# A change to a kernel

A Trainium2 kernel in Tile. Each change is traced through the code before it is run; then its result is given, and at the end why.

## The inputs

From the reference program:

~~~python
D_MODEL = 1024
BATCH = 1
SEQ = 256
DEPTH = 1
GRID_W = 64
D_MIX = D_MODEL
HEAD_DIM = 64
N_Q_HEADS = 8
N_KV_HEADS = 2
GQA_GROUP = N_Q_HEADS // N_KV_HEADS
ATTN_W = N_Q_HEADS * HEAD_DIM
KV_W = N_KV_HEADS * HEAD_DIM
LRU_W = D_MIX - ATTN_W
LRU_BLOCKS = 8
LRU_BW = LRU_W // LRU_BLOCKS
LRU_C = 8.0
CONV_W = 4
CONV_PAD_L = 2
ROPE_THETA = 10000.0
ROPE_HALF = HEAD_DIM // 2
Q_BLOCK = 128
N_EXPERTS = 32
TOP_K = 4
D_FF = D_MODEL
SWIGLU_ALPHA = 1.702
SWIGLU_LIMIT = 7.0
MOE_BLOCK = 256
NORM_EPS = 1e-5
IN_W = ATTN_W + 2 * KV_W + 2 * LRU_W
kernel_name = 'hybrid_attn_rglru_moe_encoder'
_drawn_inputs = setup_inputs
def setup_inputs(seed: int = 0) -> dict:
    key = jax.random.key(seed)
    ks = jax.random.split(key, 32)
    f32 = jnp.float32
    L = DEPTH
    def nrm(k, shape, fan_in):
        return jax.random.normal(k, shape, f32) * (fan_in ** -0.5)
    def gain(k, shape):
        return 1.0 + 0.05 * jax.random.normal(k, shape, f32)
    def bias(k, shape, s=0.01):
        return s * jax.random.normal(k, shape, f32)
    u = jax.random.uniform(ks[10], (L, 2, LRU_W), f32, minval=0.9, maxval=0.999)
    sgm = u ** (1.0 / LRU_C)
    lru_lam = jnp.log(sgm) - jnp.log1p(-sgm)
    return {
        'x': jax.random.normal(ks[0], (BATCH, SEQ, D_MODEL), f32),
        'norm1_g': gain(ks[1], (L, D_MODEL)),
        'w_in': nrm(ks[2], (L, D_MODEL, IN_W), D_MODEL),
        'q_norm_g': gain(ks[3], (L, HEAD_DIM)),
        'k_norm_g': gain(ks[4], (L, HEAD_DIM)),
        'conv_w': nrm(ks[5], (L, CONV_W, LRU_W), CONV_W),
        'conv_b': bias(ks[6], (L, LRU_W)),
        'lru_wa': nrm(ks[7], (L, 2, LRU_BLOCKS, LRU_BW, LRU_BW), LRU_BW),
        'lru_ba': bias(ks[8], (L, 2, LRU_W), 0.1),
        'lru_wi': nrm(ks[9], (L, 2, LRU_BLOCKS, LRU_BW, LRU_BW), LRU_BW),
        'lru_bi': bias(ks[11], (L, 2, LRU_W), 0.1),
        'lru_lam': lru_lam,
        'attn_out_g': gain(ks[12], (L, ATTN_W)),
        'lru_out_g': gain(ks[13], (L, LRU_W)),
        'w_out': nrm(ks[14], (L, D_MIX, D_MODEL), D_MIX),
        'norm2_g': gain(ks[15], (L, D_MODEL)),
        'w_router': nrm(ks[16], (L, D_MODEL, N_EXPERTS), D_MODEL),
        'b_router': bias(ks[17], (L, N_EXPERTS)),
        'w_gate': nrm(ks[18], (L, N_EXPERTS, D_MODEL, D_FF), D_MODEL),
        'b_gate': bias(ks[19], (L, N_EXPERTS, D_FF)),
        'w_up': nrm(ks[20], (L, N_EXPERTS, D_MODEL, D_FF), D_MODEL),
        'b_up': bias(ks[21], (L, N_EXPERTS, D_FF)),
        'w_down': nrm(ks[22], (L, N_EXPERTS, D_FF, D_MODEL), D_FF),
        'b_down': bias(ks[23], (L, N_EXPERTS, D_MODEL)),
        'final_g': gain(ks[24], (D_MODEL,)),
    }
def setup_inputs(seed=0):
    import zlib
    import numpy as np
    out = dict(_drawn_inputs(seed))
    spreads = {}
    factors = {'b_gate': 8.0, 'b_up': 23.963, 'b_down': 8.0}
    for name, (base, spread) in spreads.items():
        noise = np.random.default_rng([zlib.crc32(name.encode()), seed]).standard_normal(out[name].shape)
        drawn = base * np.exp(spread * noise) if base else spread * noise
        out[name] = __import__('jax').numpy.asarray(drawn.astype(out[name].dtype))
    for name, factor in factors.items():
        out[name] = (out[name] * factor).astype(out[name].dtype)
    return out
~~~

## The kernel

This version passes the check below. Parts that the changes do not touch are left out, as marked.

~~~python
import math
from contextlib import ExitStack
import numpy as np
import concourse.bass as bass
import concourse.tile as tile
from concourse import mybir
from concourse.masks import make_identity
F32 = mybir.dt.float32
BF = mybir.dt.bfloat16
I32 = mybir.dt.int32
F32R = mybir.dt.float32r
AF = mybir.ActivationFunctionType
OP = mybir.AluOpType
# ... lines 14 to 16 left out
D = 1024
T = 256
NT = T // 128
KC = D // 128
# ... lines 21 to 24 left out
LC = LW // 128
E = 32
# ... lines 27 to 29 left out
GRID_W = 64
# ... lines 31 to 33 left out
def rope_table():
# ... lines 35 to 37 left out
    pos = np.stack([tok // GRID_W, tok % GRID_W], 1).astype(np.float32)
    ang = (pos[:, :, None] * inv[None, None, :].astype(np.float32)).astype(np.float32)
# ... lines 40 to 45 left out
def packs(a):
# ... lines 47 to 51 left out
    wr = np.asarray(a["w_router"])[0].reshape(KC, 128, E).transpose(1, 0, 2).reshape(128, -1)
    br = np.broadcast_to(np.asarray(a["b_router"]).reshape(1, E), (128, E))
    return {"pack_a": np.ascontiguousarray(cols),
            "pack_b": np.ascontiguousarray(np.concatenate([rope] + heads + lru, 1)),
            "pack_c": np.ascontiguousarray(np.concatenate([wr, br], 1))}
def bc(ap, shape):
    return ap.to_broadcast(shape)
def body(ctx, tc, A, out):
    nc = tc.nc
# ... lines 61 to 66 stand in the diff
    prm = cst.tile([128, NCOL], F32, name="prm")
    nc.sync.dma_start(prm, A["pack_a"])
    x1 = cst.tile([128, NT, D], F32, name="x1")
    x_d = A["x"][0].rearrange("(t p) d -> p t d", p=128)
    for t in range(NT):
        nc.sync.dma_start(x1[:, t, :], x_d[:, t, :])
    w_in_d = A["w_in"][0].rearrange("(k p) n -> p k n", p=128)
    wi = {}
    def load_w_in(i, parts=1):
        wi[i] = slot([128, KC, 256])
        n = KC // parts
        for j in range(parts):
# ... lines 79 to 87 stand in the diff
    make_identity(nc, ident)
    eps = cst.tile([128, 1], F32, name="eps")
# ... lines 90 to 102 stand in the diff
                        base=0, channel_multiplier=-1)
        G.iota(iota, pattern=[[1, 256]], base=1, channel_multiplier=0, allow_small_or_imprecise_dtypes=True)
        G.tensor_tensor(e4, ident[0:96, 0:32], ident[0:96, 32:64], OP.add)
        G.tensor_tensor(emask, e4, ident[0:96, 64:96], OP.add)
        G.tensor_tensor(wr, wr, bc(pcols("norm2_g", KC)[:, :, None], [128, KC, E]), OP.mult)
    pos = cst.tile([128, NT, E], F32, name="pos")
    gates = cst.tile([128, NT, E], F32, name="gates")
    cnti = cst.tile([1, E], I32, name="cnti")
# ... lines 111 to 114 left out
    def rsqrt(pool, ss, n, scale, eps):
        v = pool.tile([128, n], F32, name=f"rs_v{n}")
        y = pool.tile([128, n], F32, name=f"rs_y{n}", bufs=4 if n < 20 else 1)
        q = pool.tile([128, n], F32, name=f"rs_q{n}")
        V.tensor_scalar(v, ss, scale, eps, op0=OP.mult, op1=OP.add)
        yi = y.bitcast(I32)
        V.tensor_scalar(yi, v.bitcast(I32), 1, None, op0=OP.logical_shift_right)
# ... lines 122 to 124 left out
            V.scalar_tensor_tensor(q, q, -0.5, v, op0=OP.mult, op1=OP.mult)
            V.scalar_tensor_tensor(y, q, 1.5, y, op0=OP.add, op1=OP.mult)
        return y
    w_out_d = A["w_out"][0].rearrange("(c k p) n -> c p k n", k=2, p=128)
    srcs = [A[n][0].rearrange("e (c k p) n -> e c p k n", k=2, p=128) for n in ("w_gate", "w_up", "w_down")]
    plan = [("o", 0, c) for c in (0, 1, 2, 3)] + [(m, e, c) for e in range(E) for m in range(3) for c in range(4)]
    loaded = {}
    def prefetch(n):
# ... lines 133 to 139 stand in the diff
            prefetch(1)
        return [loaded.pop((m, e, c)) for c in range(4)]
    gs = cst.tile([128, NT, 1], F32, name="gs")
    psum = {}
    g = locals()
    front(tc, ctx, A, g)
    experts(tc, A, out, g)
def front(tc, outer, A, g):
    nc = tc.nc
    V, S, G, PE = nc.vector, nc.scalar, nc.gpsimd, nc.tensor
    cst, slot, x1, wi = g["cst"], g["slot"], g["x1"], g["wi"]
    ident, ones = g["ident"], g["ones"]
    pcol, pcols, rsqrt = g["pcol"], g["pcols"], g["rsqrt"]
    prefetch, weights = g["prefetch"], g["weights"]
    load_w_in, A = g["load_w_in"], g["A"]
# ... lines 155 to 162 stand in the diff
            return pp.tile(shape, dt, name="ps", tag="ps")
        pw = ps([128, 128])
        for _ in range(14):
            PE.transpose(pw, ident, ident)
        pkb = fr.tile([128, 384 + 4 * LC * 64], F32, name="pkb")
        nc.sync.dma_start(pkb, A["pack_b"])
        rope = pkb[:, 0:256].rearrange("p (t c d) -> p t c d", t=NT, c=2)
        qkg = pkb[:, 256:384].rearrange("p (u d) -> p u d", u=2)
        wg = pkb[:, 384:].rearrange("p (k d c j) -> p k d c j", k=2, d=2, c=LC)
        load_w_in(2)
        load_w_in(0)
        ss1 = fr.tile([128, NT], F32, name="ss1")
        xT = slot([128, KC, T])
        xH = slot([128, KC, T], F32R)
        xL = slot([128, KC, T], F32R)
        S.activation(ss1, ones[:, 0:NT], AF.Square)
        lam = pcols("lru_lam", 8)
        cc = fr.tile([128, 8], F32, name="cc")
        cch = fr.tile([128, 8], F32, name="cch")
        e1 = fr.tile([128, 8], F32, name="e1")
        e2 = fr.tile([128, 8], F32, name="e2")
        e3 = fr.tile([128, 8], F32, name="e3")
        S.activation(e1, lam, AF.Abs)
        S.activation(e1, e1, AF.Exp, scale=-1.0)
        V.tensor_scalar(e2, e1, 2.0, None, op0=OP.add)
# ... lines 188 to 194 left out
        for t in range(NT):
            S.activation(scr[:, t, :], x1[:, t, :], AF.Square, accum_out=ss1[:, t:t + 1])
        xu = fr.tile([128, LC, 260], F32, name="xu", tag="xu")
        xc = fr.tile([128, LC, T], F32, name="xc", tag="xc")
        G.memset(xu[:, :, 0:2], 0.0)
        G.memset(xu[:, :, 258:260], 0.0)
        def x_trans(t):
            r = []
            for kg in range(2):
                p = ps([128, 4, 128])
                for k in range(4):
                    kk = kg * 4 + k
                    PE.transpose(p[:, k, :], x1[:, t, kk * 128:(kk + 1) * 128], ident)
# ... lines 208 to 211 left out
        for i, p in enumerate(px):
            t, kg = i // 2, i % 2
            qd = (slice(None), slice(kg * 4, kg * 4 + 4), slice(t * 128, (t + 1) * 128))
            V.tensor_tensor(xT[qd], p, bc(pcols("norm1_g", 4, kg * 4)[:, :, None], [128, 4, 128]), OP.mult)
            S.activation(xH[qd], xT[qd], AF.Copy)
            G.tensor_tensor(xL[qd], xT[qd], xH[qd].bitcast(F32), OP.subtract)
        rstd1 = rsqrt(fr, ss1, NT, 1.0 / D, 1e-5)
# ... lines 219 to 222 left out
        V.tensor_scalar(e2, lam, 0.0, 4.0, op0=OP.min, op1=OP.mult)
        V.tensor_tensor(cc, e3, e2, OP.add)
        V.tensor_scalar(cch, cc, 0.5, None, op0=OP.mult)
        hb = fr.tile([128, 16], F32, name="hb")
        V.tensor_scalar(hb, pcols("lru_ba", 16), 0.5, None, op0=OP.mult)
        rbc = fr.tile([128, T], F32, name="rbc")
        wh, wl = {}, {}
        def split_high(i, eng=None):
            wh[i] = slot([128, KC, 256], F32R)
            if eng is None:
                S.activation(wh[i], wi[i], AF.Copy)
            else:
                eng.tensor_copy(wh[i], wi[i])
        def split_low(i, eng):
            wl[i] = slot([128, KC, 256], F32R)
            eng.tensor_tensor(wl[i], wi[i], wh[i].bitcast(F32), OP.subtract)
        def proj_channel(i, h):
            p = ps([128, T])
            cs = slice(h * 128, (h + 1) * 128)
            if i not in wh:
                for k in range(KC):
                    PE.matmul(p, lhsT=wi[i][:, k, cs], rhs=xT[:, k, :], start=k == 0, stop=k == KC - 1)
# ... lines 245 to 248 left out
        def proj_high(p, i, h):
            cs = slice(h * 128, (h + 1) * 128)
            for k in range(KC):
                PE.matmul(p, lhsT=wh[i][:, k, cs], rhs=xH[:, k, :], start=k == 0, stop=False)
                PE.matmul(p, lhsT=wh[i][:, k, cs], rhs=xL[:, k, :], start=False, stop=False)
        def proj_low(p, i, h):
            cs = slice(h * 128, (h + 1) * 128)
            for k in range(KC):
                PE.matmul(p, lhsT=wl[i][:, k, cs], rhs=xH[:, k, :], start=False, stop=k == KC - 1)
        def conv_tap(c, p):
            V.tensor_tensor(xu[:, c, 2:2 + T], p, rbc, OP.mult)
            S.activation(xc[:, c, :], xu[:, c, 0:T], AF.Identity, scale=pcol("conv_w", c),
# ... lines 261 to 265 left out
        TH = slot([128, 2, LC, T])
        TI = slot([128, 2, LC, T])
        AA = slot([128, 2, LC, T])
        def gates_z(c, d):
            p = ps([128, 2, T])
            for kd_ in range(2):
                for n in range(2):
                    sl = slice(n * 64, n * 64 + 64)
                    PE.matmul(p[sl, kd_, :], lhsT=wg[sl, kd_, d, c, :], rhs=xc[sl, c, :], start=True, stop=True)
            return p
        def gates_act(c, d, p):
            j = d * LC + c
            S.activation(TH[:, d, c, :], p[:, 0, :], AF.Tanh, scale=0.5, bias=hb[:, j:j + 1])
            S.activation(TI[:, d, c, :], p[:, 1, :], AF.Tanh, scale=0.5, bias=hb[:, 8 + j:9 + j])
            S.activation(AA[:, d, c, :], TH[:, d, c, :], AF.Exp, scale=cc[:, j:j + 1], bias=cc[:, j:j + 1])
            S.activation(TH[:, d, c, :], TH[:, d, c, :], AF.Tanh, scale=cch[:, j:j + 1], bias=cch[:, j:j + 1])
        def gates_ti(c):
            V.scalar_tensor_tensor(TI[:, :, c, :], TI[:, :, c, :], 1.0, bc(xc[:, c:c + 1, :], [128, 2, T]),
                                   op0=OP.add, op1=OP.mult)
        p0 = proj_channel(3, 0)
        pb = ps([128, NT, 128])
        for t in range(NT):
            PE.matmul(pb[:, t, :], lhsT=bc(rstd1[:, t:t + 1], [128, 128]), rhs=ident, start=True, stop=True)
        split_high(4)
        split_low(4, G)
        S.activation(rbc, pb.rearrange("p a b -> p (a b)"), AF.Copy)
# ... lines 292 to 298 stand in the diff
        for c in range(2):
            proj_high(p23[c], 4, c)
        for c in range(2):
            proj_low(p23[c], 4, c)
        conv_tap(0, p0)
        conv_sum(0)
        split_high(2)
        split_low(2, G)
# ... lines 307 to 309 left out
        split_low(0, G)
# ... lines 311 to 318 left out
        tq = fr.tile([128, NT, 2, HD], F32, name="tq")
        G.tensor_scalar(qkg[:, 0, :], qkg[:, 0, :], HD ** -0.5, None, op0=OP.mult)
        for t in range(NT):
            G.tensor_tensor(tq[:, t], rope[:, t], bc(qkg[:, 0:1, :], [128, 2, HD]), OP.mult)
            G.tensor_tensor(rope[:, t], rope[:, t], bc(qkg[:, 1:2, :], [128, 2, HD]), OP.mult)
        tk = rope
        split_low(1, G)
        hq = slot([128, NT, 768])
        rr = scr[:, 0, 0:768].rearrange("p (u n) -> p u n", u=3)
        def proj_token(i):
            p = ps([128, NT, 256])
            for t in range(NT):
                ts = slice(t * 128, (t + 1) * 128)
                for k in range(KC):
                    PE.matmul(p[:, t, :], lhsT=xL[:, k, ts], rhs=wh[i][:, k, :], start=k == 0, stop=False)
                    PE.matmul(p[:, t, :], lhsT=xH[:, k, ts], rhs=wh[i][:, k, :], start=False, stop=False)
                for k in range(KC):
                    PE.matmul(p[:, t, :], lhsT=xH[:, k, ts], rhs=wl[i][:, k, :], start=False, stop=k == KC - 1)
            return p
        def head_ss(lo, n, dst):
            for t in range(NT):
                h = hq[:, t, lo:lo + n * HD]
                V.tensor_tensor(rr[:, 0, 0:n * HD], h, h, OP.mult)
                V.tensor_reduce(dst[:, t], rr[:, 0, 0:n * HD].rearrange("p (h d) -> p h d", d=HD),
# ... lines 343 to 349 left out
        for t in range(NT):
            S.activation(hq[:, t, 512:768], pkv[:, t, :], AF.Copy, scale=rstd1[:, t:t + 1])
        split_high(6)
        split_low(6, G)
# ... lines 354 to 357 left out
        ssk = fr.tile([128, NT, NKV], F32, name="ssk")
        ssq = fr.tile([128, NT, NH], F32, name="ssq")
        kd = fr.tile([128, NT, NKV, 2, HD], F32, name="kd", tag="kd")
        head_ss(512, NKV, ssk)
        rk = rsqrt(fr, ssk.rearrange("p a b -> p (a b)"), NT * NKV, 1.0 / HD, 1e-6)
        for t in range(NT):
            kh = hq[:, t, 512:640].rearrange("p (h d) -> p h d", d=HD)
            V.tensor_tensor(kh, kh, bc(rk[:, t * 2:t * 2 + 2, None], [128, 2, HD]), OP.mult)
            a, b = rr[:, 1, 0:128], rr[:, 2, 0:128]
            for x_, u in ((a, 0), (b, 1)):
                V.tensor_tensor(x_.rearrange("p (h d) -> p h d", d=HD), kh, bc(tk[:, t, u:u + 1, :], [128, 2, HD]),
# ... lines 369 to 380 left out
        def rope_q(i, eng, t0=None):
            lo = i * 256
            w = rp if i == 0 else rr[:, 1:3]
            for t in range(NT) if t0 is None else (t0,):
                src = hq[:, t, lo:lo + 256].rearrange("p (h d) -> p h d", d=HD)
                a, b = w[:, 0], w[:, 1]
                for x_, u in ((a, 0), (b, 1)):
                    eng.tensor_tensor(x_.rearrange("p (h d) -> p h d", d=HD), src,
                                      bc(tq[:, t, u:u + 1, :], [128, 4, HD]), OP.mult)
# ... lines 390 to 392 left out
                eng.tensor_tensor(o4[:, :, 0, :], a4[:, :, 0, :], b4[:, :, 1, :], OP.subtract)
                eng.tensor_tensor(o4[:, :, 1, :], a4[:, :, 1, :], b4[:, :, 0, :], OP.add)
        gg = slot([128, 2, LC, T])
# ... lines 396 to 399 left out
        def gate_gelu(h, eng):
            cs = slice(2 * h, 2 * h + 2)
            S.activation(gt[:, cs], gx[:, cs], AF.Square)
            eng.tensor_scalar(gt[:, cs], gt[:, cs], 0.044715, 1.0, op0=OP.mult, op1=OP.add)
            eng.tensor_tensor(gt[:, cs], gt[:, cs], gx[:, cs], OP.mult)
            S.activation(gt[:, cs], gt[:, cs], AF.Tanh, scale=math.sqrt(2.0 / math.pi))
        qT = fr.tile([128, 4, T], F32, name="qT", tag="xu")
        kT = fr.tile([128, NKV, T], F32, name="kT")
        def k_trans():
            p = ps([128, NKV, NT, 128])
            for v in range(NKV):
                for t in range(NT):
                    PE.transpose(p[:, v, t, :], kd[:, t, v].rearrange("p u d -> p (u d)"), ident)
            S.activation(kT.rearrange("p a b -> p (a b)"), p.rearrange("p v a b -> p (v a b)"), AF.Copy)
        def q_trans(t):
            p = ps([128, 4, 128])
            for j in range(4):
                PE.transpose(p[:, j, :], hq[:, t, j * 128:(j + 1) * 128], ident)
            S.activation(qT[:, :, t * 128:(t + 1) * 128], p, AF.Copy)
        at = pkb[:, 384:896].rearrange("p (c q) -> p c q", c=LC)
        mx = fr.tile([128, NT, 8], F32, name="mx")
        sm = fr.tile([128, NT, 8], F32, name="sm")
        ssa = fr.tile([128, NT], F32, name="ssa")
        mT = slot([128, KC, T])
        pso = {}
        def scores(t, v):
            pv = [ps([128, 2, T]) for _ in range(2)]
            for jj in range(2):
                for u in range(2):
                    sl = slice(u * 64, u * 64 + 64)
                    PE.matmul(pv[u][:, jj, :], lhsT=qT[sl, 2 * v + jj, t * 128:(t + 1) * 128],
                              rhs=kT[sl, v, :], start=True, stop=True)
            return pv
        def score_exp(t, v, pv):
            for u in range(2):
                V.tensor_reduce(mx[:, t, 4 * v + u:4 * v + u + 3:2], pv[u], axis=AX.X, op=OP.max)
            hs = slice(4 * v, 4 * v + 4)
            f = rq[:, t * 8 + 4 * v:t * 8 + 4 * v + 4]
            V.scalar_tensor_tensor(mx[:, t, hs], mx[:, t, hs], -1.0, f, op0=OP.mult, op1=OP.mult)
            pb = slot([128, 2, 4, T])
            for h in range(4):
                hh = 4 * v + h
                S.activation(pb[:, 0, h, :], pv[h % 2][:, h // 2, :], AF.Exp, scale=f[:, h:h + 1],
                             bias=mx[:, t, hh:hh + 1], accum_out=sm[:, t, hh:hh + 1])
            return pb
        def normalize(t, v, pb):
            hs = slice(4 * v, 4 * v + 4)
            V.reciprocal(sm[:, t, hs], sm[:, t, hs])
            if t == 1:
                G.tensor_tensor(pb[:, 0], pb[:, 0], bc(sm[:, t, hs, None], [128, 4, T]), OP.mult)
# ... lines 450 to 452 left out
        def p_trans(pb):
            pr = pb[:, 0]
            pT = pb[:, 1].rearrange("p h (kc q) -> p h kc q", kc=2)
            for hh in range(2):
                p = ps([128, 2, 2, 128])
                for h2 in range(2):
                    for kc in range(2):
                        PE.transpose(p[:, h2, kc, :], pr[:, hh * 2 + h2, kc * 128:(kc + 1) * 128], ident)
                S.activation(pT[:, 2 * hh:2 * hh + 2], p, AF.Copy)
        def attend(t, v, pb):
            if t not in pso:
                pso[t] = ps([128, 4, 128]) if t == 0 else pt_([128, 4, 128], "pu", 1)
# ... lines 465 to 472 left out
        def attend_end(t):
            po = pso[t]
            V.tensor_tensor(mT[:, 0:4, t * 128:(t + 1) * 128], po,
                            bc(pcols("attn_out_g", 4)[:, :, None], [128, 4, 128]), OP.mult)
            S.activation(at, po, AF.Square)
        def attend_sum():
            at1 = fr.tile([128, 128], F32, name="at1")
            V.tensor_reduce(at1, at.rearrange("p c q -> p q c"), axis=AX.X, op=OP.add)
            return at1
        def attend_ss(t, at1):
            p = ps([128, 1]) if t == 0 else pt_([128, 1], "pg", 1)
            PE.matmul(p, lhsT=at1, rhs=ones[:, 0:1], start=True, stop=True)
            V.tensor_copy(ssa[:, t:t + 1], p)
        bl = {}
        def bias_load(h):
            bl[h] = fr.tile([32, FF], F32, name="bl", tag=("xc", "xu")[h])
            nc.gpsimd.dma_start(bl[h], A[("b_gate", "b_up")[h]][0])
        def bias_split(h, i):
            b = bl[h]
            if i == 0:
                S.activation(b3[0:32, h], b, AF.Copy)
                G.tensor_tensor(b, b, b3[0:32, h], OP.subtract)
            elif i == 1:
                b2 = fr.tile([32, FF], BF, name="b2", tag="kd")
                S.activation(b2, b, AF.Copy)
                G.tensor_tensor(b, b, b2, OP.subtract)
                S.activation(b3[32:64, h], b2, AF.Copy)
            else:
                S.activation(b3[64:96, h], b, AF.Copy)
        def lru_mix(d):
# ... lines 503 to 505 left out
            else:
                G.tensor_tensor(TI[:, d], TI[:, d], TH[:, d], OP.mult)
                G.tensor_tensor(TH[:, d], AA[:, d], TI[:, d], OP.mult)
                G.tensor_tensor(TI[:, d], TI[:, d], TH[:, d], OP.add)
        def lru_scan(d):
            for c in range(LC):
                a, b, o = AA[:, d, c, :], TI[:, d, c, :], TH[:, d, c, :]
                if d == 1:
                    a, b, o = a[:, ::-1], b[:, ::-1], o[:, ::-1]
# ... lines 515 to 520 stand in the diff
        rope_q(0, G)
        k_trans()
        gates_ti(2)
        gates_ti(3)
        for d in range(2):
            S.activation(TH[:, d], TH[:, d], AF.Sqrt, scale=-1.0)
        S.activation(e1, e1, AF.Tanh)
        for t in range(NT):
            V.tensor_scalar(hq[:, t, 256:512], pq[1][:, t, :], rstd1[:, t:t + 1], None, op0=OP.mult)
            rope_ss(t)
            rope_q(1, V, t)
        rq = rsqrt(fr, ssq.rearrange("p a b -> p (a b)"), NT * NH, 1.0 / HD, 1e-6)
        pg0 = [proj_channel(5, c) for c in range(2)]
        q_trans(0)
        ps00, ps01 = scores(0, 0), scores(0, 1)
        lru_mix(1)
# ... lines 537 to 543 stand in the diff
        g["late_constants"]()
        normalize(0, 0, pb00)
        lru_mix(0)
        normalize(0, 1, pb01)
        lru_scan(0)
        lru_scan(1)
        G.tensor_tensor(TH[:, 0], TH[:, 0], TH[:, 1], OP.add)
        gate_evac(1, pg1)
        p_trans(pb00)
        p_trans(pb01)
        gate_gelu(1, V)
        ps10 = scores(1, 0)
# ... lines 556 to 561 stand in the diff
        at0 = attend_sum()
        V.scalar_tensor_tensor(gx, gt, 1.0, gx, op0=OP.add, op1=OP.mult)
# ... lines 564 to 575 stand in the diff
            for k in range(4):
                kk = half * 4 + k
                PE.matmul(p, lhsT=mT[:, kk, t * 128:(t + 1) * 128],
                          rhs=wo[kk // 2][:, kk % 2, d * 512:(d + 1) * 512], start=k == 0, stop=k == 3)
            return p
        def out_add(p, rs, t, d):
            xs = x1[:, t, d * 512:(d + 1) * 512]
            V.scalar_tensor_tensor(xs, p, rs, xs, op0=OP.mult, op1=OP.add)
        def rms(ss, n):
            S.activation(ss, ss, AF.Sqrt, scale=1.0 / n, bias=eps)
            V.reciprocal(ss, ss)
        ss2 = fr.tile([128, NT, 2], F32, name="ss2")
        pa0 = [out_proj(ps([128, 512]), 0, 0, d) for d in range(2)]
# ... lines 589 to 593 left out
        pl0 = [out_proj(ps([128, 512]), 1, 0, d) for d in range(2)]
        pl_ = ps([128, NT])
        for t in range(NT):
            PE.matmul(pl_[:, t:t + 1], lhsT=gs1[:, t * 128:(t + 1) * 128], rhs=ones[:, 0:1], start=True, stop=True)
# ... lines 598 to 602 left out
        def x2_sq(t, d):
            S.activation(pkb[:, 896:1408], x1[:, t, d * 512:(d + 1) * 512], AF.Square,
                         accum_out=ss2[:, t, d:d + 1])
        def x2_eps(t):
            V.tensor_scalar(ss2[:, t, 0:1], ss2[:, t, 0:1], 1.0 / D, 1e-5, op0=OP.mult, op1=OP.add)
# ... lines 608 to 613 left out
        pa_ = outer.enter_context(tc.tile_pool(name="pa", bufs=1, space=PSUM))
        pe_ = outer.enter_context(tc.tile_pool(name="pe", bufs=1, space=PSUM))
        def pt_(shape, tag="pt", bufs=2):
            return pe_.tile(shape, F32, name=tag, tag=tag, bufs=bufs)
        acc = [[pa_.tile([128, 512], F32, name=f"acc{t}{d}") for d in range(2)] for t in range(NT)]
        g["psum"].update(ps=pt_, acc=acc)
        def x2_trans(t, kg):
            p = pt_([128, 4, 128])
            for k in range(4):
                kk = kg * 4 + k
                PE.transpose(p[:, k, :], x1[:, t, kk * 128:(kk + 1) * 128], ident)
# ... lines 625 to 627 left out
        def x2_rstd(t):
            S.activation(rstd2[:, t], ss2[:, t, 1:2], AF.Sqrt, scale=1.0 / D, bias=ss2[:, t, 0:1])
            V.reciprocal(rstd2[:, t], rstd2[:, t])
        lg = fr.tile([128, NT, E], F32, name="lg")
        m8 = fr.tile([128, NT, 8], F32, name="m8")
        sel = fr.tile([128, NT, E], F32, name="sel")
        eq = fr.tile([128, NT, E], F32, name="eq")
        pre = fr.tile([128, NT, E], F32, name="pre")
        need = fr.tile([128, NT, 1], F32, name="need")
        def logits(t, kg):
            for k in range(4 * kg, 4 * kg + 4):
                PE.matmul(pl[:, t, :], lhsT=x2T[:, k, t * 128:(t + 1) * 128], rhs=wr[:, k, :],
                          start=k == 0, stop=k == KC - 1)
        def choose(t):
            V.scalar_tensor_tensor(lg[:, t], pl[:, t], rstd2[:, t], br, op0=OP.mult, op1=OP.add)
            V.max(out=m8[:, t], in_=lg[:, t])
            thr = bc(m8[:, t, TOPK - 1:TOPK], [128, E])
            V.tensor_tensor(sel[:, t], lg[:, t], thr, OP.is_gt)
            V.tensor_tensor(eq[:, t], lg[:, t], thr, OP.is_equal)
            V.tensor_reduce(need[:, t], sel[:, t], axis=AX.X, op=OP.add)
            V.tensor_tensor_scan(pre[:, t], ones[:, 0:E], eq[:, t], need[:, t], op0=OP.mult, op1=OP.add)
            V.scalar_tensor_tensor(eq[:, t], pre[:, t], float(TOPK), eq[:, t], op0=OP.is_le, op1=OP.mult)
            V.tensor_tensor(sel[:, t], sel[:, t], eq[:, t], OP.add)
        def open_acc(t, d):
            PE.matmul(acc[t][d], lhsT=ident, rhs=x1[:, t, d * 512:(d + 1) * 512], start=True, stop=False)
        pl1 = out_proj(acc[1][1], 1, 1, 0)
# ... lines 654 to 659 stand in the diff
        bias_split(0, 2)
        bias_split(1, 1)
        pl1 = out_proj(acc[1][0], 1, 1, 1)
        out_add(pl1, ssl[:, 1:2], 1, 1)
        attend_ss(1, at1)
        rms(ssa[:, 1:2], LW)
        x2T = slot([128, KC, T])
        for kg in range(2):
            x2_evac(x2_trans(0, kg), 0, kg)
        pa1 = out_proj(acc[0][1], 0, 1, 0)
# ... lines 670 to 673 left out
        pl = pt_([128, NT, E], "pg", 1)
# ... lines 675 to 677 left out
        pa1 = out_proj(acc[0][0], 0, 1, 1)
        px = x2_trans(1, 0)
        S.activation(x2T[:, 0:4, 128:256], px, AF.Copy)
# ... lines 681 to 688 left out
        pk = pt_([128, NT, E], "pu", 1)
        PE.matmul(pk[:, 0], lhsT=upper, rhs=sel[:, 0], start=True, stop=True)
        PE.matmul(pk[:, 1], lhsT=ones, rhs=sel[:, 0], start=True, stop=False)
# ... lines 692 to 694 left out
        PE.matmul(pk[:, 1], lhsT=upper, rhs=sel[:, 1], start=False, stop=True)
        pc = pt_([1, E])
        for t in range(NT):
            PE.matmul(pc, lhsT=ones[:, 0:1], rhs=sel[:, t], start=t == 0, stop=t == NT - 1)
        open_acc(0, 0)
        V.scalar_tensor_tensor(pos, pk, 1.0, sel, op0=OP.add, op1=OP.mult)
        V.tensor_copy(cnti, pc)
        nm = fr.tile([128, NT, 1], F32, name="nm")
        G.tensor_scalar(nm, m8[:, :, 0:1], -1.0, None, op0=OP.mult)
        for t in range(NT):
            S.activation(gates[:, t], lg[:, t], AF.Exp, bias=nm[:, t, :])
        G.tensor_tensor(gates, gates, sel, OP.mult)
def experts(tc, A, out, g):
# ... lines 708 to 742 stand in the diff
            p = ps([128, 4, 2, 64])
            for c in range(4):
                PE.transpose(p[:, c].rearrange("p a b -> p (a b)"), xr[:, c * 128:(c + 1) * 128], ident)
            V.tensor_tensor(dst.rearrange("p (h c) s -> p c h s", h=2), p, n2, OP.mult)
        def ffn1(w, xT, e, which, tag="pu"):
            p = ps([128, 512], tag, 1)
            for h in range(2):
                PE.matmul(p[h * 64:h * 64 + 64, :], lhsT=bc(emask[:, e:e + 1], [96, 64]),
                          rhs=b3[:, which, h * 512:(h + 1) * 512], start=True, stop=False)
            for k in range(KC):
                for h in range(2):
                    PE.matmul(p[h * 64:h * 64 + 64, :], lhsT=xT[:, k, :],
                              rhs=w[k // 2][:, k % 2, h * 512:(h + 1) * 512], start=False, stop=k == KC - 1)
            return p
        def act_gate(p, gp):
            sg = wk.tile([128, 512], F32, name="sg", tag="sg")
            V.tensor_scalar(gp, p, LIMIT, None, op0=OP.min)
            S.activation(sg, gp, AF.Sigmoid, scale=ALPHA)
            V.tensor_tensor(gp, gp, sg, OP.mult)
        def act_up(p, gp):
            u = wk.tile([128, 512], F32, name="sg", tag="sg")
            V.tensor_scalar(u, p, LIMIT, -LIMIT, op0=OP.min, op1=OP.max)
            V.scalar_tensor_tensor(gp, u, 1.0, gp, op0=OP.add, op1=OP.mult)
        def h_trans(h, hT):
            p = ps([128, 4, 128])
            for c in range(4):
                PE.transpose(p[:, c, :], h[:, c * 128:(c + 1) * 128], ident)
            S.activation(hT, p.rearrange("p a b -> p (a b)"), AF.Copy)
        def ffn2(w, hT, flip):
            p = ps([128, 512], "pu", 1)
            for j in range(KC):
                hf, c = j // 4, j % 4
                for q in range(2):
                    d = q ^ flip
                    PE.matmul(p[q * 64:q * 64 + 64, :], lhsT=hT[:, c * 128 + hf * 64:c * 128 + hf * 64 + 64],
                              rhs=w[j // 2][:, j % 2, d * 512:(d + 1) * 512], start=j == 0, stop=j == KC - 1)
            return p
        def overflow(cnt, fn, b=1):
            with tc.If(cnt > 64 * b, preferred_fallthrough_block=False):
# ... lines 782 to 794 stand in the diff
                    PE.transpose(p[:, t, d, :], gd[:, t, d].rearrange("p a b -> p (a b)"), ident)
            gT = wk.tile([128, NT, 2, 128], F32, name="gT")
            S.activation(gT, p, AF.Copy)
            return gT
        def add_b_down():
            bs = slot([E, D + T])
            bd, gts = bs[:, 0:D], bs[:, D:].rearrange("p (t q) -> p t q", t=NT)
            nc.gpsimd.dma_start(bd, A["b_down"][0])
            p = ps([E, NT, 128])
            for t in range(NT):
                PE.transpose(p[:, t, :], gates[:, t, :], ident)
            V.tensor_copy(gts, p)
            for t in range(NT):
                for d in range(2):
                    PE.matmul(acc[t][d], lhsT=gts[:, t, :], rhs=bd[:, d * 512:(d + 1) * 512], start=False, stop=False)
        st = {}
        gs = g["gs"]
        def gate_norm():
            V.tensor_reduce(gs, gates, axis=AX.X, op=OP.add)
            V.reciprocal(gs, gs)
            V.tensor_tensor(gates, gates, bc(gs, [128, NT, E]), OP.mult)
        def pair_scatter(gT, last):
# ... lines 817 to 863 stand in the diff
            pg = ffn1(wg, xT, e, 0, "pg")
            if not last:
# ... lines 866 to 877 stand in the diff
                gather_trans(xr, xT)
                overflow(cnt, ov_out(e, wd))
            else:
                overflow(cnt, ov_gate(e, wg))
                overflow(cnt, ov_up(e, wu))
            if e % 2 == 0 and e > 0:
# ... lines 884 to 915 stand in the diff
    with ExitStack() as ctx:
        body(ctx, tc, A, out)
def kernel(**inputs):
    import concourse.bacc as _bacc
    from concourse.bass_utils import run_bass_kernel_spmd as _run
    nc = _bacc.Bacc("TRN2", target_bir_lowering=False, num_devices=1)
    arrays, A = {}, {}
    src = {n: inputs[n] for n in _INS}
    src.update(packs(inputs))
    for name, a in src.items():
        a = np.ascontiguousarray(a)
        arrays[f"in_{name}_dram"] = a
        A[name] = nc.dram_tensor(f"in_{name}_dram", a.shape, mybir.dt.from_np(a.dtype), kind="ExternalInput").ap()
    out = nc.dram_tensor("out_0_dram", (1, T, D), F32, kind="ExternalOutput").ap()
    with tile.TileContext(nc) as tc:
        build(tc, A, out)
    r = _run(nc, [arrays], core_ids=[0])
    return r.results[0]["out_0_dram"]
~~~

## The check

Each version is built for the chip and then run in the instruction-level simulator with its race detector on. The run must end, and the outputs must be finite and agree with the reference within bounds. A version can fail by a data race, a semaphore race, a deadlock, NaN or inf, wrong values, a read of memory that it has not written, or a refusal by the build. The simulator fills memory that was never written with NaN and refuses most reads of bytes that still belong to an earlier tile. Tile gives a tile its slot at its first write; tiles of one tag take their slots in the order in which the code first writes them, while other ready work may be reordered; a deadlock over slots is found when the kernel is built.

## Change 1, to the kernel above

~~~diff
--- before.py
+++ after.py
@@ -61,6 +61,8 @@
     V, S, G, PE = nc.vector, nc.scalar, nc.gpsimd, nc.tensor
     ring = ctx.enter_context(tc.tile_pool(name="ring", bufs=RING))
     cst = ctx.enter_context(tc.tile_pool(name="cst", bufs=1))
+    fctx = ExitStack()
+    fr = fctx.enter_context(tc.tile_pool(name="fr", bufs=1))
     ctx.enter_context(tc.manual_schedule())
     def slot(shape, dt=F32):
         return ring.tile(shape, dt, name="w", tag="w")
@@ -79,9 +81,8 @@
             nc.sync.dma_start(wi[i][:, j * n:(j + 1) * n, :], w_in_d[:, j * n:(j + 1) * n, i * 256:(i + 1) * 256])
     load_w_in(3, 2)
     load_w_in(4)
-    wrb = cst.tile([128, KC + 1, E], F32, name="wrb")
+    wrb = fr.tile([128, KC + 1, E], F32, name="wrb")
     wr, br = wrb[:, 0:KC], wrb[:, KC]
-    fgrow = cst.tile([KC, 128], F32, name="fgrow")
     scr = slot([128, NT, D])
     b3 = cst.tile([96, 2, FF], BF, name="b3")
     ident = cst.tile([128, 128], F32, name="ident")
@@ -90,13 +91,13 @@
     V.memset(eps, 1e-5)
     magic = cst.tile([128, 20], I32, name="magic")
     V.memset(magic, 0x5F3759DF)
-    ones = cst.tile([128, 128], F32, name="ones")
+    ones = fr.tile([128, 128], F32, name="ones")
     V.memset(ones, 1.0)
-    upper = cst.tile([128, 128], F32, name="upper")
+    upper = fr.tile([128, 128], F32, name="upper")
     rstd2 = cst.tile([128, NT, 1], F32, name="rstd2")
     iota = cst.tile([128, 4, 64], F32, name="iota")
     emask = cst.tile([96, E], BF, name="emask")
-    e4 = cst.tile([96, E], F32, name="e4")
+    e4 = fr.tile([96, E], F32, name="e4")
     def late_constants():
         G.memset(upper, 1.0)
         G.affine_select(out=upper, in_=upper, pattern=[[1, 128]], compare_op=OP.is_gt, fill=0.0,
@@ -133,7 +134,11 @@
         for _ in range(n):
             m, e, c = plan.pop(0)
             s = slot([128, 2, D])
-            nc.sync.dma_start(s, w_out_d[c] if m == "o" else srcs[m][e, c])
+            if (m, e, c) == (2, E - 1, 3):
+                for k in range(2):
+                    nc.sync.dma_start(s[:, k], srcs[m][e, c][:, k])
+            else:
+                nc.sync.dma_start(s, w_out_d[c] if m == "o" else srcs[m][e, c])
             loaded[m, e, c] = s
     def weights(m, e):
         while (m, e, 3) not in loaded:
@@ -155,8 +160,8 @@
     scr, wr, br, b3 = g["scr"], g["wr"], g["br"], g["b3"]
     pos, gates, cnti, upper = g["pos"], g["gates"], g["cnti"], g["upper"]
     eps, rstd2 = g["eps"], g["rstd2"]
-    with ExitStack() as ctx:
-        fr = ctx.enter_context(tc.tile_pool(name="fr", bufs=1))
+    fr = g["fr"]
+    with g["fctx"] as ctx:
         pctx = ctx.enter_context(ExitStack())
         pp = pctx.enter_context(tc.tile_pool(name="pf", bufs=8, space=PSUM))
         def ps(shape, dt=F32):
@@ -292,7 +297,6 @@
         load_w_in(1)
         load_w_in(5)
         load_w_in(6)
-        nc.sync.dma_start(g["fgrow"], A["final_g"].rearrange("(n p) -> n p", p=128))
         nc.sync.dma_start(g["wrb"].rearrange("p a b -> p (a b)"), A["pack_c"])
         p1 = proj_channel(3, 1)
         p23 = [ps([128, T]) for _ in range(2)]
@@ -515,6 +519,7 @@
                 V.tensor_tensor_scan(o, a, b, 0.0, op0=OP.mult, op1=OP.add)
         prefetch(2)
         pq = [proj_token(0), proj_token(1)]
+        prefetch(3)
         for t in range(NT):
             V.tensor_scalar(hq[:, t, 0:256], pq[0][:, t, :], rstd1[:, t:t + 1], None, op0=OP.mult)
         head_ss(0, 4, ssq[:, :, 0:4])
@@ -537,7 +542,9 @@
         pb00 = score_exp(0, 0, ps00)
         pb01 = score_exp(0, 1, ps01)
         q_trans(1)
+        prefetch(2)
         pg1 = [proj_channel(6, c) for c in range(2)]
+        prefetch(2)
         gate_evac(0, pg0)
         gate_gelu(0, G)
         bias_load(0)
@@ -556,6 +563,7 @@
         attend(0, 0, pb00)
         attend(0, 1, pb01)
         ps11 = scores(1, 1)
+        prefetch(2)
         pb10 = score_exp(1, 0, ps10)
         attend_end(0)
         pb11 = score_exp(1, 1, ps11)
@@ -564,12 +572,14 @@
         V.scalar_tensor_tensor(gx, TH[:, 0], 0.25, gx, op0=OP.mult, op1=OP.mult)
         for c in range(LC):
             S.activation(mT[:, LC + c, :], gx[:, c, :], AF.Copy, scale=pcol("lru_out_g", c))
+        prefetch(3)
         S.activation(gt, gx, AF.Square)
         normalize(1, 0, pb10)
         normalize(1, 1, pb11)
         bias_load(1)
         gs1 = fr.tile([128, T], F32, name="gs1")
         V.tensor_reduce(gs1, gt.rearrange("p c q -> p q c"), axis=AX.X, op=OP.add)
+        prefetch(1)
         wo = weights("o", 0)
         ssl = fr.tile([128, NT], F32, name="ssl")
         def out_proj(p, half, t, d):
@@ -654,6 +664,7 @@
         out_add(pl1, ssl[:, 1:2], 1, 0)
         attend(1, 0, pb10)
         attend(1, 1, pb11)
+        prefetch(2)
         attend_end(1)
         x2_rstd(0)
         at1 = attend_sum()
@@ -708,35 +719,31 @@
     nc = tc.nc
     V, S, G, PE = nc.vector, nc.scalar, nc.gpsimd, nc.tensor
     slot, x1, pos, gates, rstd2 = g["slot"], g["x1"], g["pos"], g["gates"], g["rstd2"]
-    ident, ones, iota, emask, b3, cnti = g["ident"], g["ones"], g["iota"], g["emask"], g["b3"], g["cnti"]
+    ident, iota, emask, b3, cnti = g["ident"], g["iota"], g["emask"], g["b3"], g["cnti"]
     pcols, rsqrt, weights = g["pcols"], g["rsqrt"], g["weights"]
     with ExitStack() as ctx:
         wk = ctx.enter_context(tc.tile_pool(name="wk", bufs=1))
         ps, acc = g["psum"]["ps"], g["psum"]["acc"]
         go = [wk.tile([128, 512], F32, name=f"go{b}") for b in range(3)]
         Y = [wk.tile([128, 512], F32, name=f"Y{d}") for d in range(2)]
-        xo = [wk.tile([128, 512], F32, name=f"xo{b}") for b in range(2)]
+        xo = wk.tile([128, KC, 64], F32, name="xo")
+        gTo = wk.tile([128, NT, 128], F32, name="gTo")
         n2 = bc(pcols("norm2_g", KC).rearrange("p (h c) -> p c h", h=2)[:, :, :, None], [128, 4, 2, 64])
         ssf = wk.tile([128, NT, 2], F32, name="ssf")
-        gTo = xo[0][:, 0:256].rearrange("p (t q) -> p t q", t=NT)
-        xo = [x_.rearrange("p (k s) -> p k s", k=KC) for x_ in xo]
-        slo = wk.tile([128, NT, 64], F32, name="slo")
-        def select(e, b, scaled=True):
-            sl = slo if b else wk.tile([128, NT, 64], F32, name="sl")
-            V.tensor_tensor(sl, bc(iota[:, b:b + 1, :], [128, NT, 64]),
-                            bc(pos[:, :, e:e + 1], [128, NT, 64]), OP.is_equal)
-            if not scaled:
-                return sl
-            sr = slo if b else wk.tile([128, NT, 64], F32, name="sr")
-            V.tensor_tensor(sr, sl, bc(rstd2, [128, NT, 64]), OP.mult)
-            return sl, sr
+        def pick(eng, dst, e, b, weight):
+            for t in range(NT):
+                eng.tensor_scalar(dst[:, t], iota[:, b], pos[:, t, e:e + 1], weight[:, t], op0=OP.is_equal, op1=OP.mult)
+        def select(e, b):
+            sr = wk.tile([128, NT, 64], F32, name="sro" if b else "sr")
+            pick(V, sr, e, b, rstd2)
+            return sr
         def gather(sl):
             p = ps([128, 512])
             for t in range(NT):
                 for h in range(2):
-                    PE.matmul(p[h * 64:h * 64 + 64, :], lhsT=sl[1][:, t, :], rhs=x1[:, t, h * 512:(h + 1) * 512],
+                    PE.matmul(p[h * 64:h * 64 + 64, :], lhsT=sl[:, t, :], rhs=x1[:, t, h * 512:(h + 1) * 512],
                               start=t == 0, stop=t == NT - 1)
-            xr = wk.tile([128, 512], F32, name="xr")
+            xr = wk.tile([128, 512], F32, name="sg", tag="sg")
             S.activation(xr, p, AF.Copy)
             return xr
         def gather_trans(xr, dst):
@@ -782,13 +789,13 @@
                 fn(b)
                 if b < 3:
                     overflow(cnt, fn, b + 1)
-        def combine(e, sl):
-            if e % 2 == 0:
-                st["gd"] = wk.tile([128, NT, 2, 2, 64], F32, name="gd")
-            for d in range(2):
-                G.tensor_tensor(st["gd"][:, :, d, (e % 2) ^ d, :], sl[0], bc(gates[:, :, e:e + 1], [128, NT, 64]), OP.mult)
-        def pair_weights():
-            gd = st["gd"]
+        def combine(e):
+            gd = wk.tile([128, NT, 2, 2, 64], F32, name="gd", tag="gd")
+            for u in range(2):
+                for d in range(2):
+                    pick(G, gd[:, :, d, u ^ d, :], e - 1 + u, 0, gates[:, :, e - 1 + u:e + u])
+            return gd
+        def pair_weights(gd):
             p = ps([128, NT, 2, 128])
             for t in range(NT):
                 for d in range(2):
@@ -817,47 +824,48 @@
             for t in range(NT):
                 for d in range(2):
                     PE.matmul(acc[t][d], lhsT=gT[:, t, d, :], rhs=Y[d], start=False, stop=last)
+        def one_weights(gT, eng, e, b):
+            gdo = wk.tile([128, NT, 2, 64], F32, name="gd", tag="gd")
+            for u in range(2):
+                pick(eng, gdo[:, :, u], e, b, gates[:, :, e:e + 1])
+            p = ps([128, NT, 128])
+            for t in range(NT):
+                PE.transpose(p[:, t, :], gdo[:, t].rearrange("p a b -> p (a b)"), ident)
+            S.activation(gT, p, AF.Copy)
+        def one_scatter(gT, y, last):
+            for t in range(NT):
+                for d in range(2):
+                    hs = slice(d * 64, d * 64 + 64)
+                    PE.matmul(acc[t][d], lhsT=gT[hs, t, :], rhs=y[hs, :], start=False, stop=last)
         def ov_gate(e, wg):
             def fn(b):
-                x_ = xo[min(b, 2) - 1]
-                gather_trans(gather(select(e, b)), x_)
-                act_gate(ffn1(wg, x_, e, 0), go[b - 1])
+                gather_trans(gather(select(e, b)), xo)
+                act_gate(ffn1(wg, xo, e, 0), go[b - 1])
             return fn
         def ov_up(e, wu):
             def fn(b):
-                x_ = xo[min(b, 2) - 1]
-                if b > 1:
-                    gather_trans(gather(select(e, b)), x_)
-                act_up(ffn1(wu, x_, e, 1), go[b - 1])
+                gather_trans(gather(select(e, b)), xo)
+                act_up(ffn1(wu, xo, e, 1), go[b - 1])
                 h_trans(go[b - 1], go[b - 1])
             return fn
         def ov_out(e, wd):
             def fn(b):
-                sl = select(e, b, False)
-                gdo = wk.tile([128, NT, 2, 64], F32, name="sg", tag="sg")
-                for u in range(2):
-                    V.tensor_tensor(gdo[:, :, u, :], sl, bc(gates[:, :, e:e + 1], [128, NT, 64]), OP.mult)
-                p = ps([128, NT, 128])
-                for t in range(NT):
-                    PE.transpose(p[:, t, :], gdo[:, t].rearrange("p a b -> p (a b)"), ident)
-                S.activation(gTo, p, AF.Copy)
+                one_weights(gTo, V, e, b)
                 S.activation(go[b - 1], ffn2(wd, go[b - 1], 0), AF.Copy)
-                for t in range(NT):
-                    for d in range(2):
-                        hs = slice(d * 64, d * 64 + 64)
-                        PE.matmul(acc[t][d], lhsT=gTo[hs, t, :], rhs=go[b - 1][hs, :], start=False, stop=False)
+                one_scatter(gTo, go[b - 1], False)
             return fn
         sl = select(0, 0)
         xT = wk.tile([128, KC, 64], F32, name="xT")
         gather_trans(gather(sl), xT)
         gate_norm()
-        combine(0, sl)
         S.activation(ssf[:, 0, 0:1], gs[:, 0], AF.Sigmoid)
         for e in range(E):
             last = e == E - 1
             wg, wu, wd = weights(0, e), weights(1, e), weights(2, e)
             cnt = nc.values_load(cnti[:, e:e + 1], engines=(ET.PE, ET.DVE, ET.Activation), min_val=0, max_val=T)
             gp = wk.tile([128, 512], F32, name="gp")
+            if e % 2 == 1 and not last:
+                gd = combine(e)
             if not last:
                 sl = select(e + 1, 0)
                 overflow(cnt, ov_gate(e, wg))
@@ -866,12 +874,14 @@
                 overflow(cnt, ov_up(e, wu))
             act_gate(pg, gp)
             act_up(ffn1(wu, xT, e, 1), gp)
-            if e % 2 == 1:
-                gT = pair_weights()
+            if e >= E - 2:
+                g1 = wk.tile([128, NT, 128], F32, name="g1")
+                one_weights(g1, G, e, 0)
+            elif e % 2 == 1:
+                gT = pair_weights(gd)
             if not last:
                 xr = gather(sl)
-                combine(e + 1, sl)
-            hT = wk.tile([128, 512], F32, name="hT")
+            hT = wk.tile([128, 512], F32, name="gd", tag="gd")
             h_trans(gp, hT)
             if not last:
                 xT = wk.tile([128, KC, 64], F32, name="xT")
@@ -884,32 +894,38 @@
                 pair_scatter(gT, False)
             if e == 2:
                 add_b_down()
-            py = ffn2(wd, hT, e % 2)
-            for q in range(2):
-                S.activation(Y[q ^ (e % 2)][q * 64:q * 64 + 64, :], py[q * 64:q * 64 + 64, :], AF.Copy)
+            if e < E - 2:
+                py = ffn2(wd, hT, e % 2)
+                for q in range(2):
+                    S.activation(Y[q ^ (e % 2)][q * 64:q * 64 + 64, :], py[q * 64:q * 64 + 64, :], AF.Copy)
+            else:
+                S.activation(Y[e % 2], ffn2(wd, hT, 0), AF.Copy)
             if e == E - 2:
-                fgb = slot([128, NT, D])[:, 0]
+                one_scatter(g1, Y[0], False)
+                fgs = slot([128, NT, D])
+                fgb, fgrow = fgs[:, 0], fgs[0:KC, 1, 0:128]
+                nc.gpsimd.dma_start(fgrow, A["final_g"].rearrange("(n p) -> n p", p=128))
                 for h in range(2):
                     p = ps([128, 4, 128])
                     for c in range(4):
                         k = h * 4 + c
-                        PE.matmul(p[:, c, :], lhsT=bc(ident[0:KC, k:k + 1], [KC, 128]), rhs=g["fgrow"],
+                        PE.matmul(p[:, c, :], lhsT=bc(ident[0:KC, k:k + 1], [KC, 128]), rhs=fgrow,
                                   start=True, stop=True)
                     V.tensor_copy(fgb[:, h * 512:(h + 1) * 512], p.rearrange("p a b -> p (a b)"))
         S.activation(ssf[:, 0, 0:1], gs[:, 0], AF.Sqrt)
         overflow(cnt, ov_out(E - 1, wd))
-        pair_scatter(gT, True)
+        one_scatter(g1, Y[1], True)
         res, dump = slot([128, NT, D]), slot([128, NT, D])
         o_d = out[0].rearrange("(t p) d -> t p d", p=128)
         for t in range(NT):
             for d in range(2):
                 S.activation(dump[:, t, d * 512:(d + 1) * 512], acc[t][d], AF.Square, accum_out=ssf[:, t, d:d + 1])
+                V.tensor_tensor(res[:, t, d * 512:(d + 1) * 512], acc[t][d], fgb[:, d * 512:(d + 1) * 512], OP.mult)
             V.tensor_tensor(ssf[:, t, 0:1], ssf[:, t, 0:1], ssf[:, t, 1:2], OP.add)
             S.activation(ssf[:, t, 0:1], ssf[:, t, 0:1], AF.Sqrt, scale=1.0 / D, bias=g["eps"])
             V.reciprocal(ssf[:, t, 0:1], ssf[:, t, 0:1])
-            for d in range(2):
-                V.scalar_tensor_tensor(res[:, t, d * 512:(d + 1) * 512], acc[t][d], ssf[:, t, 0:1],
-                                       fgb[:, d * 512:(d + 1) * 512], op0=OP.mult, op1=OP.mult)
+            V.tensor_scalar(res[:, t, 0:512], res[:, t, 0:512], ssf[:, t, 0:1], None, op0=OP.mult)
+            S.activation(res[:, t, 512:D], res[:, t, 512:D], AF.Copy, scale=ssf[:, t, 0:1])
             nc.sync.dma_start(o_d[t], res[:, t, :])
 _INS = ["x", "w_in", "w_out", "w_gate", "b_gate", "w_up", "b_up", "w_down", "b_down", "final_g"]
 def build(tc, A, out):
~~~

### Trace

1. Hunks in order.
- `fctx`/`fr`: pool `fr` opens in `body`, ahead of `manual_schedule()`.
- `wrb`, `ones`, `upper`, `e4` move from `cst` to `fr`; the `fgrow` tile goes.
- `prefetch`: the tile of (2, 31, 3) is loaded by two DMAs.
- `front` takes `g["fr"]` and closes `g["fctx"]`; the early `fgrow` DMA goes.
- Prefetches of 3, 2, 2, 2, 3, 1 and 2 are added, on ring tag `w`.
- `experts`: one `xo`, a separate `gTo`, `pick`/`select` by `tensor_scalar`, and `xr` under tag `sg`.
- `combine` builds the pair's `gd`, tag `gd`.
- `one_weights` (`gdo`, tag `gd`) and `one_scatter` are new; `ov_gate`, `ov_up`, `ov_out` are rewritten.
- Loop: `combine(e)` on odd e, `g1` for e = 30 and 31, `hT` under tag `gd`, new `Y` handling.
- `fgrow` becomes a corner of a ring tile, and the final scaling is split.

2. Lifetime of the moved constants. Are `ones`, `upper`, `wrb` or `e4` read after `front`? `ones` leaves the unpacking in `experts`, and the printed bodies there name none of `ones`, `upper`, `wrb` and `e4`. `late_constants` reads `upper`, `e4` and `wr`, and is called in `front` before `fr` closes. The writers `V.memset(ones, 1.0)`, `G.memset(upper, 1.0)` and the `g["wrb"]` DMA keep their names. Since `g = locals()` is taken after `fr` and `fctx` exist, both lookups succeed.

3. Space. Per partition `wrb` is 9*32*4 = 1152 bytes, `ones` 512, `upper` 512, `e4` 128: 2304 bytes leave `cst` and enter `fr`. During `front` the total falls by the 512 of `fgrow`. In `wk`, one 2048-byte `xo`, `slo`, `sl`, `xr` and `hT` lose slots of their own, while `gTo` (1024), `g1` (1024) and `sro` (512) arrive. Space therefore shrinks in both phases.

4. The split DMA. `s[:, k]` is [128, 1024], as is `srcs[m][e, c][:, k]`; k = 0 and 1 cover the tile. Nothing is left unwritten.

5. Added prefetches. Up to `weights("o", 0)` the printed count is 2+3+2+2+2+3+1 = 15, and 17 after the one beside `attend(1, 1, pb11)`. Of those, 4 are `w_out` tiles and 13 expert tiles. With `mT` and `x2T` live, about 19 ring tiles are needed when `x2T` is first written. The value of `RING` is left out, as are other ring users, so this stays undecided.

6. `pick`. `iota[:, b]` is [128, 64], and `pos[:, t, e:e+1]` and `weight[:, t]` are [128, 1] fp32, for `rstd2` and for `gates[:, :, e:e+1]` alike. Two pointer scalars of one dtype meet the Vector rule of the Trainium skill's page on DVE scalar operands. All operands of the G form are in SBUF. The product is the old mask times the old weight.

7. Tag `sg`, one slot because `wk` has `bufs=1`. Trip e = 0: `act_gate` writes `sg`, used up by the multiply; `act_up` writes `u`, used up by its second instruction; `gather(sl)` writes `xr`. Then come `h_trans(gp, hT)`, which uses no `sg`, and `gather_trans(xr, xT)`, the last read of `xr`. Does an overflow body allocate `sg` between write and read of `xr`? `overflow(cnt, ov_out(e, wd))` comes after `gather_trans`, and `ov_out` no longer takes `sg`. Inside `ov_gate`, `xr` is read before `act_gate` takes the slot. The tag holds one live tile at a time.

8. Tag `gd`, again one slot: `wk.tile([128, NT, 2, 2, 64], F32, name="gd", tag="gd")`, `gdo` under the same tag, and `hT = wk.tile([128, 512], F32, name="gd", tag="gd")`. None passes `bufs`, so all share one 2048-byte slot. Trip e = 0:
- `combine` is skipped (even e) and so is `pair_weights`.
- `h_trans(gp, hT)` writes `hT` by `S.activation(hT, ...)`; `hT` takes the slot.
- `gather_trans(xr, xT)` runs.
- `overflow(cnt, ov_out(e, wd))` traces an `If`, and its body calls `one_weights(gTo, V, e, b)`. The first `pick` writes `gdo`, which needs the `gd` slot.
- Only later comes `py = ffn2(wd, hT, e % 2)`, whose matmuls take `lhsT=hT[:, c * 128 + hf * 64:...]`.

9. Can `gdo` get the slot before `ffn2` reads `hT`? The release of `hT` depends on all its accessors, and the last are the 16 matmuls of that `ffn2`. `gdo` is written by V inside the `If`, and PE transposes `gdo` in the same body. The `If` is scheduled as one unit, code order is kept under `manual_schedule()`, and the `ffn2` of `hT` stands after the block. So V waits for PE to finish `ffn2`, while PE cannot reach it before its transposes of `gdo`. The cycle is closed.

10. Does a small count avoid it? `with tc.If(cnt > 64 * b, ...)` is a runtime branch; its body is traced and given slots whatever `cnt` will be. The nested bodies for b = 2 and 3 ask for the slot too. In the version before, `gdo` used tag `sg`, whose last holder was finished by then, and `hT` had its own slot; the two changes together create the conflict.

11. Other `gd` uses. Trip e = 1: `combine(1)` writes `gd` after `ffn2` of trip 0, and `pair_weights(gd)` reads it before `hT` is written; legal order. Trip e = 30: `gdo` for `g1` is transposed before `hT` is written, but the overflow conflict recurs. Trip e = 31: `ov_out(E - 1, wd)` follows the loop, after `ffn2`, so no conflict there. The conflict appears in trips 0 to 30.

12. Pairing at the end. `gT` from trip 29 is scattered in trip 30 before `Y` is rewritten; e = 30 goes through `Y[0]` and e = 31 through `Y[1]`, each with `one_scatter`. Rows 0-63 and 64-127 of `ffn2(wd, hT, 0)` hold the two column halves, matching `hs`. The accumulators are covered.

13. Tail. `fgrow` is partitions 0-7 of `fgs[:, 1, 0:128]`, written by its DMA before the matmuls, apart from `fgb`. `res` gets `acc` times the gain, then each half is scaled by `ssf` before the store. Values agree with the old formula.

14. Weighing. The certain fault is the one-slot tag `gd`: `hT` is live across the overflow block that allocates `gdo`. It arises already at e = 0 and on every schedule, since code order fixes it. The ring question of step 5 is only possible, and would also be a slot deadlock. No value or race fault was found ahead of it. The forecast is that the build finds the cycle over slots.

Verdict before the run: it deadlocks (chance of passing: 4 in 100).

### Result

The version deadlocked.

~~~text
DeadlockException: Deadlock detected!
Tile gd_1568 (needed by I-1567, BassTileConditionalBlock from kernel.py::788) is waiting for a slot of tag 'gd' (without tag= or offset=, a tile's tag is its name) of pool 'wk' (bufs=1); all of that tag's slots are held by gd_1553.
Tile w_2180 (needed by I-2181, InstDMACopy from kernel.py::141) is waiting for a slot of tag 'w' (without tag= or offset=, a tile's tag is its name) of pool 'ring' (bufs=20); all of that tag's slots are held by w_1080, w_1082, w_1682, w_1684, w_1686, w_1688, w_1690, w_1692, w_1694, w_1696, w_1698, w_1700, w_1702, w_2172, w_2174, w_2176, w_2178, w_954, w_956, w_967.
If the tiles on a line above must be live at the same time, raise bufs= for their tag or give some of them another tag.
  line 946, in kernel: with tile.TileContext(nc) as tc:
~~~

## Trying a fix

Steps 8 and 9 found it: `gd_1568`, wanted by the conditional block, is `gdo`; `gd_1553` is `hT`. The `w_2180` line follows, its ring waiting behind the stalled tensor engine. `gdo` goes under `sg`, free after `gather_trans`, so `hT` keeps its sharing.

~~~diff
--- before.py
+++ after.py
@@ -826,5 +826,5 @@
                     PE.matmul(acc[t][d], lhsT=gT[:, t, d, :], rhs=Y[d], start=False, stop=last)
         def one_weights(gT, eng, e, b):
-            gdo = wk.tile([128, NT, 2, 64], F32, name="gd", tag="gd")
+            gdo = wk.tile([128, NT, 2, 64], F32, name="sg", tag="sg")
             for u in range(2):
                 pick(eng, gdo[:, :, u], e, b, gates[:, :, e:e + 1])
~~~

The overflow block no longer asks for `hT`'s slot, and `sg` is idle there because `xr` was last read by `gather_trans`. In trips 30 and 31 `gdo` stands after `act_up` and before any `xr`, so the tag holds one live tile. Its 1024 bytes fit the 2048-byte slot, so no space is added. The risk left is a fault in the rewritten pairing or tail hidden behind this deadlock; the formulas read as equal. Chance of passing: 89 in 100.

The patched version passed the check.

The run confirms that moving `gdo` to `sg` removes the deadlock, and with no ring line edited the `w` wait went too; the patched version was not run on a chip. The patch cures the fault. It gives up only the place of `gdo` in the `gd` merge: in trip 30 the loop's `xr` now takes the slot of `sg` after `gdo`. The forecast's "before any xr" is false: an `xr` of `ov_gate` precedes it there.

## Why change 1 failed

Tiles of one tag share its `bufs` slots, as the message states, and a conditional block is scheduled as one unit. So a slot that the block needs must come free before it, without help from code that cannot be placed ahead of it. The use of `hT` after the block broke that rule: its `ffn2` writes a tile of the one-slot tag `pu`, as does the `ffn2` inside `ov_out`, and tiles of one tag are first written in code order. Before the change two things protected these lines: `hT` had a slot of its own, and `gdo` took `sg`.

On a chip. The build stops while the instructions are being ordered, so no program exists and nothing reaches a chip.

The trace in hindsight. The forecast was right. Steps 8 and 9 decided it, and step 10 rightly removed the escape through a small count. The recount agrees: 15 prefetched tiles up to `weights("o", 0)`, 17 with the next, 16 matmuls in `ffn2`, trips 0 to 30 exposed. Step 5 left `RING` open because its line is left out; the message gives bufs=20, and the patched version passes with each added prefetch, so that doubt closes. Step 9 took the keeping of code order partly from the name `manual_schedule()`, which is a guess; the message bears out the block as the waiter.

To carry over. When tiles are merged under one tag of a `bufs=1` pool, list for each tile its first write and last access, read or write, in code order, including the tiles written inside every `tc.If` body that stands between them. A tile live across such a block must not share its only slot with a tile the block writes, unless its later uses can be placed ahead of the block.
